# A change to a kernel

A Trainium2 kernel in Tile. Each change is traced through the code before it is run; then its result is given, and at the end why.

## The inputs

From the reference program:

~~~python
D_MODEL = 1024
BATCH = 1
SEQ = 1024
DEPTH = 1
EPS = 1e-6
A_HEAD_DIM = 64
A_HEADS_PER_GROUP = 4
A_GROUPS = ((128, 1), (512, 4), (2048, 16))
A_HEADS = A_HEADS_PER_GROUP * len(A_GROUPS)
A_WIDTH = A_HEADS * A_HEAD_DIM
A_OUT = A_HEADS_PER_GROUP * A_HEAD_DIM
A_ROT_DIM = A_HEAD_DIM // 4
A_ROPE_THETA = 500000.0
B_HEADS = 8
B_NOPE = 64
B_ROPE = 32
B_QK = B_NOPE + B_ROPE
B_V = 64
B_Q_RANK = 512
B_KV_RANK = 256
B_ROPE_THETA = 10000.0
B_BLOCK = 128
B_OUT = B_HEADS * B_V
D_FF = 4 * D_MODEL
IN_A = 3 * A_WIDTH
IN_B = B_Q_RANK + B_KV_RANK + B_ROPE
IN_G = 2 * D_MODEL
IN_TOTAL = IN_A + IN_B + IN_G
kernel_name = "hybrid_dilated_swa_mla_block"
_drawn_inputs = setup_inputs
def setup_inputs(seed: int = 0) -> dict:
    key = jax.random.key(seed)
    ks = jax.random.split(key, 18)
    f = jnp.float32
    def w(k, shape):
        return jax.random.normal(k, shape, f) * (shape[0] ** -0.5)
    def gain(k, n):
        return 1.0 + 0.05 * jax.random.normal(k, (n,), f)
    return {
        "x": jax.random.normal(ks[0], (BATCH, SEQ, D_MODEL), f),
        "norm_mix_pre": gain(ks[1], D_MODEL),
        "w_in": w(ks[2], (D_MODEL, IN_TOTAL)),
        "b_gate": 0.02 * jax.random.normal(ks[3], (IN_G,), f),
        "mla_q_norm": gain(ks[4], B_Q_RANK),
        "mla_w_uq": w(ks[5], (B_Q_RANK, B_HEADS * B_QK)),
        "mla_kv_norm": gain(ks[6], B_KV_RANK),
        "mla_w_ukv": w(ks[7], (B_KV_RANK, B_HEADS * (B_NOPE + B_V))),
        "w_o_a": w(ks[8], (A_OUT, D_MODEL)),
        "w_o_b": w(ks[9], (B_OUT, D_MODEL)),
        "w_out": w(ks[10], (D_MODEL, D_MODEL)),
        "norm_mix_post": gain(ks[11], D_MODEL),
        "norm_mlp_pre": gain(ks[12], D_MODEL),
        "w_ff1": w(ks[13], (D_MODEL, D_FF)),
        "w_ff2": w(ks[14], (D_FF, D_MODEL)),
        "norm_mlp_post": gain(ks[15], D_MODEL),
    }
def setup_inputs(seed=0):
    import zlib
    import numpy as np
    out = dict(_drawn_inputs(seed))
    spreads = {}
    factors = {'b_gate': 8.0}
    for name, (base, spread) in spreads.items():
        noise = np.random.default_rng([zlib.crc32(name.encode()), seed]).standard_normal(out[name].shape)
        drawn = base * np.exp(spread * noise) if base else spread * noise
        out[name] = __import__('jax').numpy.asarray(drawn.astype(out[name].dtype))
    for name, factor in factors.items():
        out[name] = (out[name] * factor).astype(out[name].dtype)
    return out
~~~

## The kernel

This version passes the check below. Parts that the changes do not touch are left out, as marked.

~~~python
from contextlib import ExitStack
from itertools import chain
import numpy as np
import concourse.bass as bass
import concourse.tile as tile
from concourse import mybir
from concourse.masks import make_identity
from concourse._compat import with_exitstack
F32 = mybir.dt.float32
F32R = mybir.dt.float32r
AF = mybir.ActivationFunctionType
ALU = mybir.AluOpType
AX = mybir.AxisListType
P = 128
S = 1024
D = 1024
KT = D // P
TT = S // P
# ... lines 19 to 24 left out
QR, KVR, ROPE = 512, 256, 32
BH, BQK, BV = 8, 96, 64
# ... lines 27 to 49 left out
def tile_hybrid_block(ctx: ExitStack, tc: tile.TileContext, a: dict):
    nc = tc.nc
    V, C, G, PE, SP = nc.vector, nc.scalar, nc.gpsimd, nc.tensor, nc.sync
    def pool(stack, name, side="left", **kw):
        return stack.enter_context(tc.tile_pool(name=name, bufs=1, side=side, reuse_waits="tile", **kw))
    def psum_pool(stack, name):
        return stack.enter_context(tc.tile_pool(name=name, bufs=1, space=bass.MemoryType.PSUM, reuse_waits="tile"))
    ctx.enter_context(tc.manual_schedule())
    const = pool(ctx, "const")
    dram = ctx.enter_context(tc.tile_pool(name="dram", bufs=1, space=bass.MemoryType.DRAM))
# ... lines 60 to 67 left out
    def bank(name, tag="n", bufs=None):
        return ps[0].tile([P, 512], F32, tag=tag, name=name, bufs=bufs or nbank[tag])
    def split(hi, lo, src, sub=None):
        C.copy(hi, src)
        (sub or V).tensor_sub(lo, src, f32(hi))
    def mm3(out, lhs, rhs, first, last):
        (lh, ll), (rh, rl) = lhs, rhs
        PE.matmul(out, lh, rh, start=first, stop=False)
        PE.matmul(out, lh, rl, start=False, stop=False)
        PE.matmul(out, ll, rh, start=False, stop=last)
    class Seven:
# ... lines 79 to 92 left out
        def times(self, out, u, name, b, first, last, cols=None):
            wh, wl = self.ops.pop((name, u)) if cols is None or cols[1] == 512 else self.ops[name, u]
            for k in range(4):
                c = slice(k * P, (k + 1) * P)
                bh, bl = self.b[b](k)
                if cols:
                    bh, bl = [x[:, slice(*cols)] for x in (bh, bl)]
                PE.matmul(out, wh[:, c], bh, start=first and k == 0, stop=False, skip_group_check=True)
                PE.matmul(out, wh[:, c], bl, start=False, stop=False, skip_group_check=True)
                PE.matmul(out, wl[:, c], bh, start=False, stop=k == 3, skip_group_check=True)
        def p1(self, u):
            z = bank("ps_z1", "n", self.n1)
            self.times(z, u, "a11", "b11", True, True)
            self.s1[u] = [z]
        def keep1(self, u):
            self.s1[u].append(self.work())
            C.copy(self.s1[u][1], self.s1[u][0])
        def p2(self, u):
            self.times(self.s1[u][0], u, "a12", "b21", False, True)
        def sums(self, u, new=None, eng=None):
            a11, _, a21, a22 = self.blocks(u)
# ... lines 114 to 121 left out
        def all_parts(self, u, x):
            if x:
                self.take(u, "a11", self.raw[u, 0][:, :512])
            s1, s2 = self.sums(u)
            yield
            self.sum_parts(u, s1, s2)
            yield
            if x:
                self.take(u, "a12", self.raw[u, 0][:, 512:])
            yield from self.late_parts(u, s2)
        def late_parts(self, u, s2, *eng):
# ... lines 133 to 136 left out
            yield
            self.take(u, "s3", s3, *eng)
            self.take(u, "s4", s4)
            yield
            self.take(u, "a22", a22)
            yield
        def unit(self, u, x, late=False):
# ... lines 144 to 147 left out
            zc, zb = bank("ps_zc", "b" if late else "c", self.nz), bank("ps_zb", "b", self.nz)
            if late:
                self.times(zc[:, :384], u, "s1", "t1", True, True, (0, 384))
# ... lines 151 to 153 left out
            yield
            if late:
                self.times(zc[:, 384:], u, "s1", "t1", False, True, (384, 512))
            else:
                self.times(zc, u, "s1", "t1", True, True)
# ... lines 159 to 163 left out
            yield
# ... lines 165 to 167 left out
            yield
            self.times(zc, u, "s4", "b22", False, True)
            V.tensor_add(u2, u2, zc)
            self.rest(u, 0, 1, u2)
            yield
# ... lines 173 to 175 left out
            yield
    HD = KT // 2
    gpre = const.tile([P, KT], F32, name="gpre")
    SP.dma_start(gpre, a["g_pre"])
    ident = const.tile([P, P], F32, name="ident")
    make_identity(nc, ident)
    mhalf = const.tile([P, TT], F32, name="mhalf")
    G.memset(mhalf, 0.5)
    C.activation(mhalf, mhalf, AF.Copy, scale=-1.0)
# ... lines 185 to 190 left out
    rq = const.tile([P, TT], F32, name="rq")
    r1 = const.tile([P, TT], F32, name="r1")
    r2 = const.tile([P, TT], F32, name="r2")
    kpe = const.tile([P, TT, ROPE], F32, name="kpe")
    def rsqrt(out, v):
        G.tensor_tensor(out, v, mhalf[:, :v.shape[1]], op=ALU.pow)
    vd = dram.tile([S, 6 * 192], F32, name="vd")
    rx = [dram.tile([192, S], F32, name=f"rx{i}") for i in range(2)]
    nx = dram.tile([1152, S], F32, name="nx")
    lat = [dram.tile([P, S], F32, name=f"lat{i}") for i in range(6)]
    st_oA, st_oB = ExitStack(), ExitStack()
    oA_pool = pool(st_oA, "oA", "right")
    oA = oA_pool.tile([P, 2, S], F32, name="oA")
    oA4 = [oA[:, i, c:c + 512] for i in range(2) for c in (0, 512)]
    st_x = ExitStack()
    X = {}
    def open_x(*names):
# ... lines 208 to 214 stand in the diff
    ptS = pool(st_p, "ptS")
    pwk = pool(st_p, "pwk")
    pop = pool(st_p, "pop")
    st_0 = ExitStack()
    p0 = pool(st_0, "p0", "right")
    xrow = [p0.tile([P, D], F32, name=f"xrow{t}") for t in range(TT)]
    rbc = p0.tile([P, 2, 512], F32, name="rbc")
    vos = oA.rearrange("p k t -> p (k t)")
    G.memset(vos[:, :1728], 1.0)
    def fetch_p(src):
        raw = praw.tile([P, 1024], F32, tag="raw", name="raw_p", bufs=4)[:, :src.shape[-1]]
        SP.dma_start(raw, src)
        return raw
    def op_p(src, sub=G):
        n = src.shape[-1]
        hi, lo = [pop.tile([P, 512], F32R, tag="op", name="op_p", bufs=17)[:, :n] for _ in range(2)]
        split(hi, lo, src, sub)
        return hi, lo
    def work_p():
        return oA4.pop() if last_unit else pwk.tile([P, 512], F32, tag="wk", name="wk", bufs=16)
    def tmp_p():
        return ptS.tile([P, 512], F32, tag="tS", name="tS_p", bufs=8)
    halves = [slice(0, 512), slice(512, S)]
# ... lines 238 to 243 left out
    def parts_v(i, m, eng=G):
        n = NV[i]
        raw = wv.pop((i, m))
        return [op_p(raw[:, c:c + n], e) for c, e in ((0, eng), (n, G))]
    row = lambda t: SP.dma_start(xrow[t], a["x"][t * P:(t + 1) * P, :])
    for k in range(KT):
        xraw.append([work_p() for _ in halves])
        for j, h in enumerate(halves):
            SP.dma_start(xraw[k][j], a["xT"][k * P:(k + 1) * P, h])
# ... lines 253 to 259 left out
    SP.dma_start(bgate, a["b_gate"])
    SP.dma_start(glat, a["g_lat"])
    ss = const.tile([P, TT], F32, name="ss")
    def square(t):
        if t % 2:
            C.activation(xrow[t], xrow[t], AF.Square, accum_out=ss[:, t:t + 1])
        else:
            V.tensor_tensor_reduce(out=xrow[t], in0=xrow[t], in1=xrow[t], scale=1.0, scalar=0.0,
                                   op0=ALU.mult, op1=ALU.add, accum_out=ss[:, t:t + 1])
    w1, w2 = [], []
    for k in range(KT):
        i, kk = divmod(k, HD)
        for j in range(2):
            hi, lo = X[QUARTER[i, j]]
            C.activation(hi[:, kk], xraw[k][j], AF.Copy, scale=gpre[:, k:k + 1])
# ... lines 275 to 284 left out
    def project(tiles, out, w, n):
        for k in range(KT):
            for t in tiles:
                hi, lo = X[QUARTER[k // HD, t // HD]]
                c = slice(t % HD * P, t % HD * P + P)
                mm3(out[t][:, :n], (hi[:, k % HD, c], lo[:, k % HD, c]), w[k], k == 0, k == KT - 1)
    def store_v(t, pp, i, scale):
        vo = vos[:, t % 3 * 576:t % 3 * 576 + 576]
        v4 = vo.rearrange("p (c u d) -> p c u d", c=3, u=3)
        C.activation(v4[:, :, 0:3:2, :], pp[:, :384].rearrange("p (c e d) -> p c e d", c=3, e=2), AF.Copy, scale=scale)
        SP.dma_start(vd[t * P:(t + 1) * P, i * 576:i * 576 + 576], vo)
    out1 = [bank("ps_v", tag, 2 if tag == "n" else 3) for tag in "nnbbbccc"]
# ... lines 297 to 303 left out
    for j in range(2):
        pr = bank("ps_r", "n", 2)
        for t in range(4):
            PE.transpose(pr[:, t * P:(t + 1) * P], r[:, 4 * j + t:4 * j + t + 1].to_broadcast([P, P]), ident)
        V.tensor_copy(rbc[:, j], pr)
    for t in range(2, TT):
        store_v(t, out1[t], 0, r[:, t:t + 1])
    out2 = {t: bank("ps_v", tag, 3) for t, tag in zip(range(4), "bbbc")}
    project(range(4), out2, w2, NV[1])
    for j in (1, 0):
# ... lines 314 to 316 left out
        for k in range(KT):
            hi, lo = X[QUARTER[k // HD, j]]
            split(hi[:, k % HD], lo[:, k % HD], xraw[k][j], G)
    st_0.close()
    open_x("t4", "t3", "t2")
    out2.update({t: bank("ps_v", tag, 2 if tag == "n" else 3) for t, tag in zip(range(4, TT), "nncc")})
    project(range(4, TT), out2, w2, NV[1])
    def store_2(t, scale):
        store_v(t, out2[t], 1, scale)
        C.activation(kpe[:, t, :], out2[t][:, 384:416], AF.Copy, scale=scale)
    NU = 17
    proj = Seven(lambda u, e: fetch_p(a["w_p"][2 * u + e]), {n: (lambda k, n=n: (X[n][0][:, k], X[n][1][:, k]))
                  for n in ("b11", "b21", "b22", "t1", "t2", "t3", "t4")},
# ... lines 330 to 333 left out
    for kk in range(HD):
        (b11, b12), (b21, b22) = [xraw[k] for k in (kk, kk + HD)]
        t1 = tmp_p()
# ... lines 337 to 361 left out
    done, leave = {}, []
    def put(u, e, j, z):
        tok = halves[j]
# ... lines 365 to 381 left out
        if u < 6:
            n = (2 * (u - 2) + e) * P
            SP.dma_start(nx[n:n + P, tok], z)
        elif u < 9:
            i = min(u - 6, 1)
            if u < 8 and e == j:
                C.activation(sums[i][j], z, AF.Square)
            else:
                s_ = work_p()
                C.activation(s_, z, AF.Square)
                G.tensor_add(sums[i][j], sums[i][j], s_)
            n = 2 * (u - 6) + e
            V.tensor_scalar(z, z, glat[:, n:n + 1], None, op0=ALU.mult)
            SP.dma_start(lat[n][:, tok], z)
        else:
            if last_unit:
                leave.append((zg[2 * (u - 9) + e][:, tok], z))
            else:
                SP.dma_start(zg[2 * (u - 9) + e][:, tok], z)
    def put_first(u, z):
        o = work_p()
        C.copy(o, z)
        put(u, 0, 0, o)
    proj.work, proj.first, proj.rest = work_p, put_first, put
    def mean_square(i, rank, out):
        pp = bank("ps_st", "c", 3)
        for t in range(TT):
            PE.matmul(pp[:, t:t + 1], sums[i][t // 4][:, t % 4 * P:t % 4 * P + P], ones, start=True, stop=True)
            yield
        V.tensor_scalar(out, pp[:, :TT], 1.0 / rank, EPS, op0=ALU.mult, op1=ALU.add)
# ... lines 412 to 415 left out
    for _ in proj.all_parts(0, False):
# ... lines 417 to 419 left out
    for u in range(NU):
# ... lines 421 to 425 left out
        for _ in proj.unit(u, u >= 2):
            next(more, None)
            for _ in range(2):
# ... lines 429 to 431 left out
        if u == 9:
            stats = chain(mean_square(0, KVR, rkv), mean_square(1, QR, rq))
# ... lines 434 to 440 left out
    pb = pool(stB, "pb", "right")
    stA = ExitStack()
    pqk = pool(stA, "pqk", "right")
    pa = pool(stA, "pa", "right")
    pmask = pool(stA, "pmask", "right")
    stR = ExitStack()
    pr_ = pool(stR, "pr", "right")
    st_w = ExitStack()
    pw = pool(st_w, "pw")
# ... lines 450 to 453 left out
    def fetch(src, rp=pw, bufs=4):
        raw = rp.tile([P, 1024], F32, tag="raw", name="raw", bufs=bufs)
        m = src.shape[-1]
        SP.dma_start(raw[:, :m], src)
        return raw[:, :m]
    def parts(raw, tag="W", size=768, bufs=8, sub=G):
        m = raw.shape[-1]
        hi = pw.tile([P, size], F32R, tag=tag, name=f"{tag}h", bufs=bufs)
        lo = pw.tile([P, size], F32R, tag=tag, name=f"{tag}l", bufs=bufs)
        split(hi[:, :m], lo[:, :m], raw, sub)
        return hi, lo
    def parts_g(raw, sub=G):
        return parts(raw, "wg", 1024, 4, sub)
# ... lines 467 to 475 left out
    def load_qk(j, g):
        for s_, (d, tag) in enumerate(((QT, "Q"), (KTt, "K"))):
            t_ = pqk.tile([HA + 1, S], F32, tag=tag, name=tag, bufs=5)
            d[j, g] = t_
            u = 6 * j + 3 * s_ + g
            for i in range(2):
                SP.dma_start(t_[8 * i:8 * i + 8], rx[i][8 * u:8 * u + 8])
            SP.dma_start(t_[16:HA], nx[48 * u:48 * u + 48])
        soon.append(lambda: G.memset(KTt[j, g][HA:HA + 1], -1.0))
    def load_v(g, pr):
        t_ = pa.tile([P, TT, 192], F32, tag="v", name="v", bufs=3)
        vt[g, pr] = t_
        c = (2 * g + pr) * 192
        src = vd[:, c:c + 192]
        if g == 0:
            SP.dma_start(t_, src.rearrange("(b p) c -> p b c", p=P))
        elif g == 1:
            src = src.rearrange("(h p d) c -> p d h c", h=2, d=4)
            for d in range(4):
                SP.dma_start(t_[:, 2 * d:2 * d + 2], src[:, d])
        else:
            SP.dma_start(t_, src.rearrange("(p b) c -> p b c", b=TT))
# ... lines 498 to 517 stand in the diff
        (V.tensor_copy if j or g else C.copy)(qh, QT[j, g][0:HA])
        C.copy(kh, KTt[j, g][0:HA])
        return qh, kh
    w_uq = [fetch(a["w_uq"][:, k * 768:k * 768 + 768]) for k in range(4)]
    fetch_q(0)
    madd, padd, p01 = [pmask.tile([P, n], F32, name=f"mask{i}") for i, n in enumerate((256, P, P))]
    ropes = p1.tile([P, S], F32, name="ropes")
    cb, sb = [ropes[:, c:c + 256].rearrange("p (t c) -> p t c", t=TT) for c in (0, 256)]
    r_ = [ropes[:, c:c + 128].rearrange("p (t c) -> p t c", c=32) for c in (512, 640, 768, 896)]
    spare = [r_[:2], r_[2:]]
    SP.dma_start(madd, a["band_add"])
    load_qk(0, 1)
    fetch_q(1)
    SP.dma_start(cb, a["cos_b"])
    SP.dma_start(sb, a["sin_b"])
    load_qk(0, 2)
    for t_, n in ((padd, "par_add"), (p01, "par_01")):
        SP.dma_start(t_, a[n])
    mgs = [pa.tile([P, 256], F32, name=f"mg{i}") for i in range(2)]
    for x in mgs:
        G.memset(x, 0.0)
    wuq = [parts(x) for x in w_uq[:2]]
    first = rounded(0, 0)
    wuq += [parts(x) for x in w_uq[2:]]
    qps = [parts_q(0)]
    while soon:
        soon.pop(0)()
    chores += [lambda: load_v(0, 0), lambda: load_qk(1, 0), lambda: load_v(1, 0), lambda: load_v(2, 0), lambda: load_qk(1, 1)]
    chores += [lambda x=x: SP.dma_start(*x) for x in leave]
# ... lines 547 to 556 left out
    def maxima(j, g, b0, qh, kh):
        n = 2 if g < 2 else 4
        pm = bank("ps_m").rearrange("p (b c) -> p b c", b=n)
        todo = []
        for b in range(b0, b0 + n):
# ... lines 562 to 567 left out
            PE.matmul(dst, tokens(qh, g, b), rhs, start=True, stop=True)
            todo.append((b, dst, mask, hi - lo))
        for b, dst, mask, m in todo:
            junk = pa.tile([P, 256], F32, tag="junk", name="junk", bufs=1)
            V.tensor_tensor_reduce(out=junk[:, :m], in0=dst, in1=mask, scale=1.0, scalar=-BIG,
                                   op0=ALU.add, op1=ALU.max, accum_out=mgs[(3 * j + g) % 2][:, 32 * b:32 * b + 1])
    def shift_a(j, g):
        row = QT[j, 0][HA:HA + 1]
        for hf in range(2):
            pm = bank("ps_mT")
            PE.transpose(pm[:, :P], mgs[(3 * j + g) % 2][:, hf * P:hf * P + P], ident)
            for b in range(4):
                src = pm[32 * b:32 * b + 1, :P]
                if g == 0:
                    C.copy(row[:, (hf * 4 + b) * P:(hf * 4 + b + 1) * P], src)
# ... lines 583 to 588 left out
    def rows(j, g):
        SP.dma_start(QT[j, g][HA:HA + 1], QT[j, 0][HA:HA + 1])
    def shifts(j):
        for g in range(3):
            for n, b in enumerate(range(0, TT, 2 if g < 2 else 4)):
                if n == 0:
                    now = near.pop()
# ... lines 596 to 600 left out
                yield 500 if j else 800
        yield 800
# ... lines 603 to 605 left out
        yield 2000
    def attend_a(j):
        pr, e = divmod(j, 2)
# ... lines 609 to 612 left out
        def pv(g, b, rhs, out, bk):
            PE.matmul(out, vt[g, pr][:, b, e * 64:e * 64 + P], rhs, start=bk not in seen, stop=False, skip_group_check=True)
            seen.add(bk)
        def keep_band(pt, f0, f1):
            for q in range(4):
                c0, c1 = max(f0, q * P), min(f1, (q + 1) * P)
                o, s_ = c0 - q * P, -1 if q % 2 else 1
                G.affine_select(out=pt[:, c0:c1], in_=pt[:, c0:c1], compare_op=ALU.is_ge, fill=0.0, base=s_ * o,
                                pattern=[[s_, c1 - c0]], channel_multiplier=-s_)
        def scores(g, b0):
            pq = bank("ps_sA")
            pt = pa.tile([P, 512], F32, tag="pA", name="pA", bufs=4)
            q, k = QT[j, g], KTt[j, g]
            if g < 2:
                n = TT if g == 0 else 2
                for b in (b0, b0 + 1):
                    lo, hi = band(b if g == 0 else b % 2, n)
                    o = (b % 2) * 256
                    PE.matmul(pq[:, o + lo:o + hi], tokens(k, g, b), other(q, g, b), start=True, stop=True)
                f0 = band(b0 if g == 0 else 0, n)[0]
                f1 = 256 + band(b0 + 1 if g == 0 else 1, n)[1]
                C.activation(pt[:, f0:f1], pq[:, f0:f1], AF.Exp, scale=A_SCALE)
                keep_band(pt, f0, f1)
                return pt
            for b in range(b0, b0 + 4):
                o = (b % 4) * P
                PE.matmul(pq[:, o:o + P], tokens(k, g, b), tokens(q, g, b), start=True, stop=True)
            C.activation(pt, pq, AF.Exp, scale=A_SCALE)
            pt4 = pt.rearrange("p (b c) -> p b c", b=4)
            V.scalar_tensor_tensor(pt4, pt4, BIG, p01.unsqueeze(1).to_broadcast([P, 4, P]), op0=ALU.min, op1=ALU.mult)
# ... lines 643 to 663 left out
        for g, b0 in [(g, b) for g in range(2) for b in range(0, TT, 2)] + [(2, 0), (2, 4)]:
            late.append((g, b0, scores(g, b0)))
            yield 350
            if len(late) > 2:
                values(*late.pop(0))
        for l in late:
            yield 420
            values(*l)
        mine, its = (slice(0, 64), slice(64, 128)) if e == 0 else (slice(64, 128), slice(0, 64))
        back = lambda x: x.rearrange("p (i k) -> p k i", k=2)
        po2 = po.rearrange("p (k i) -> p k i", k=2)
        C.copy(back(oA[mine, pr]), po2[mine])
        if e == 0:
            Lp[0] = pw.tile([P, 1024], F32, tag="raw", name="Lp", bufs=4)
        V.tensor_copy(back(Lp[0][mine]), po2[its])
        if e == 1:
            L = Lp[0]
            def norm(c):
                n = slice(c, c + P)
                V.reciprocal(L[:, n], L[:, n])
                G.tensor_mul(oA[:, pr, n], oA[:, pr, n], L[:, n])
            chores.extend(lambda c=c: norm(c) for c in range(0, S, P))
    Lp = [None]
    kvh = pkv.tile([P, 2, S], F32R, name="kvh")
    kvl = pkv.tile([P, 2, S], F32R, name="kvl")
    def rope_b(v, c, s, n):
        t1, t2 = spare[0]
        spare.reverse()
        G.tensor_mul(t1, v, c)
        G.tensor_mul(t2[:, :, 0:16], v[:, :, 16:32], s[:, :, 0:16])
        G.tensor_mul(t2[:, :, 16:32], v[:, :, 0:16], s[:, :, 16:32])
        G.tensor_add(v, t1, t2)
# ... lines 696 to 732 stand in the diff
        for hf in range(2):
            take = keys_b(0, hf)
# ... lines 735 to 746 stand in the diff
        yield 1300
        for b in range(NB):
            values_b(0, b, "n")
            yield 420
    ups = Filler(query_steps())
    def latents_kv():
        raws = [fetch(lat[i]) for i in range(2)]
        def times_r(j):
            pr = bank("ps_r")
            for t in range(4):
                PE.transpose(pr[:, t * P:(t + 1) * P], rkv[:, 4 * j + t:4 * j + t + 1].to_broadcast([P, P]), ident)
            for i in range(2):
                V.tensor_mul(raws[i][:, halves[j]], raws[i][:, halves[j]], pr)
        chores.extend(lambda j=j: times_r(j) for j in range(2))
        chores.extend(lambda i=i: split(kvh[:, i], kvl[:, i], raws[i], G) for i in range(2))
    NR = BQK + 1
    stK = ExitStack()
    KTh, KTl, QTh, QTl, mxp = [], [], [], [], []
    toks = halves
    wu = []
    def open_b():
        pk_ = pool(stK, "pk")
        mxp.append(pk_)
        for n, d, q in (("KTh", KTh, 2), ("KTl", KTl, 2), ("QTh", QTh, 1), ("QTl", QTl, 1)):
            d += [pk_.tile([NR, S], F32R, name=f"{n}{i}") for i in range(q)]
        for t_, x in [(KTh[0], -1.0), (KTh[1], -1.0), (KTl[0], 0.0), (KTl[1], 0.0), (QTl[0], 0.0)]:
            chores.append(lambda t_=t_, x=x: G.memset(f32(t_[96:97]), x))
    def third_b():
        pk_ = pool(stK, "pk3")
        for n, d in (("QTh", QTh), ("QTl", QTl)):
            d.append(pk_.tile([NR, S], F32R, name=f"{n}1"))
        G.memset(f32(QTl[1][96:97]), 0.0)
        for n, d, x in (("KTh", KTh, -1.0), ("KTl", KTl, 0.0)):
            d.append(pk_.tile([NR, S], F32R, name=f"{n}2"))
            G.memset(f32(d[2][96:97]), x)
    vB, vpool = {}, []
    def keys_b(pr, hf, tag="d"):
        tok = slice(hf * 512, hf * 512 + 512)
        pp = bank("ps_kB", tag)
        for k in range(2):
            o = slice(k * 512 + pr * P, k * 512 + pr * P + P)
            mm3(pp, (wu[0][0][:, o], wu[0][1][:, o]), (kvh[:, k, tok], kvl[:, k, tok]), k == 0, k == 1)
        def take(e):
# ... lines 790 to 802 stand in the diff
            mx[h] = mxp[0].tile([P, 2, TT], F32, tag="mx", name="mx", bufs=2)
        for hf in range(2):
            pq = bank("ps_mB", "d")
            PE.matmul(pq, QTh[h % 2][0:BQK, t * P:(t + 1) * P],
                      KTh[h % 3][0:BQK, hf * 512:hf * 512 + 512], start=True, stop=True)
            V.reduce_max(mx[h][:, hf, t:t + 1], pq, axis=AX.X)
        if t % 4 == 3:
            c = slice(t - 3, t + 1)
            V.tensor_max(mx[h][:, 0, c], mx[h][:, 0, c], mx[h][:, 1, c])
    def shift_b(h, hf):
        pq = bank("ps_mBT", "d")
        PE.transpose(pq[0:4, 0:P], mx[h][:, 0, hf * 4:hf * 4 + 4], ident)
        mT = ropes[0:4, hf * P:hf * P + P]
        C.copy(mT, pq[0:4, 0:P])
        row = ropes[96:97, toks[hf]]
        SP.dma_start(row.rearrange("o (b p) -> o b p", b=4), mT)
        return lambda: C.copy(QTh[h % 2][96:97, toks[hf]], row)
    def kpe_b(hf):
        pq = bank("ps_kpe", "d")
        for t in range(4):
            PE.transpose(pq[0:ROPE, t * P:t * P + P], kpe[:, 4 * hf + t, :], ident)
        split(KTh[0][64:96, toks[hf]], KTl[0][64:96, toks[hf]], pq[0:ROPE])
        for x in (KTh, KTl):
            V.tensor_copy(x[1][64:96, toks[hf]], f32(x[0][64:96, toks[hf]]))
    def first_b():
        yield 0
        yield 0
        for t in range(TT):
            max_b(0, t)
            yield 0
        yield 0
        put = [shift_b(0, hf) for hf in range(2)]
        yield 0
        for x in put:
            x()
        yield 0
    def values_b(bt, b, tag="d"):
        pp = bank("ps_vB", tag)
        for k in range(2):
            o = slice(k * 512 + bt * 256, k * 512 + bt * 256 + 256)
            tok = slice(b * P, (b + 1) * P)
            mm3(pp[:, :256], (kvh[:, k, tok], kvl[:, k, tok]), (wu[1][0][:, o], wu[1][1][:, o]), k == 0, k == 1)
        for u in range(2):
            i, bufs = (0, 2 * NB) if (b < NB if bt == 0 else u == 1 and 0 < b <= NB) else (1, 24 - 2 * NB)
            vtile = vpool[i].tile([P, 2, 192], F32R, tag="vB", name=f"vB_{bt}_{b}_{u}", bufs=bufs)
# ... lines 848 to 851 left out
            src = pp[:, u * 128:u * 128 + 128].rearrange("p (e d) -> p e d", e=2)
            split(dst[:, 0], dst[:, 1], src)
    open_b()
    near = [first]
    for ns in shifts(0):
        ups.run(ns)
        if soon:
            soon.pop(0)()
        elif chores:
            chores.pop(0)()
    for j in range(NJ):
# ... lines 863 to 869 left out
        for i, ns in enumerate(attend_a(j)):
# ... lines 871 to 881 left out
            if soon:
                soon.pop(0)()
            elif chores and (j < 2 or i % 2 and 2 * j - 4 < i < 10):
                chores.pop(0)()
# ... lines 886 to 898 left out
    oB = oB_pool.tile([P, 4, S], F32, name="oB")
# ... lines 900 to 902 left out
    def scores_b(h, b, hf, on_act, sub=G):
        ks, qs = slice(b * P, (b + 1) * P), slice(hf * 512, hf * 512 + 512)
        pq = bank("ps_sB", "s", 2)
        mm3(pq, (KTh[h % 3][:, ks], KTl[h % 3][:, ks]), (QTh[h % 2][:, qs], QTl[h % 2][:, qs]), True, True)
# ... lines 907 to 909 left out
        C.activation(pf, pq, AF.Exp, scale=B_SCALE)
        if on_act:
            C.copy(ph, pf)
# ... lines 913 to 916 left out
    def end_b(h, hf, po):
        c = slice(hf * 512, hf * 512 + 512)
        mine, its = (slice(0, 64), slice(64, 128)) if h % 2 == 0 else (slice(64, 128), slice(0, 64))
        if h % 2 == 0 and hf == 0:
            LpB[h // 2] = pw.tile([P, 1024], F32, tag="raw", name="LpB", bufs=4)
        C.copy(oB[mine, h // 2, c], po[mine])
        V.tensor_copy(LpB[h // 2][mine, c], po[its])
    def norm_b(pr, c, n=P, rows=slice(0, P)):
        c = slice(c * n, c * n + n)
        V.reciprocal(LpB[pr][rows, c], LpB[pr][rows, c])
        if rows.stop == P:
            V.tensor_mul(oB[:, pr, c], oB[:, pr, c], LpB[pr][:, c])
    LpB, pos, take = {}, {}, {}
    late, rows_b = [], []
    def values_times(h, b, hf, ph, pl):
        if b == 0:
            pos[h, hf] = bank("ps_oB", "o", 2)
        o = slice((h % 2) * 64, (h % 2) * 64 + P)
        vtile = vB[h // 2, b]
        mm3(pos[h, hf], (vtile[:, 0, o], vtile[:, 1, o]), (ph, pl), b == 0, b == TT - 1)
# ... lines 937 to 940 left out
    def parts_out(i, src, hi, lo):
        oh[i], ol[i] = hi, lo
        split(hi, lo, src)
    def halves_out(i, src):
        for hf in range(2):
            hi, lo = [pw.tile([P, 768], F32R, tag="W", name="ohw", bufs=8)[:, :512] for _ in range(2)]
            parts_out((i, hf), src[:, hf * 512:hf * 512 + 512], hi, lo)
    def wg_out(i, steps):
        wg = [pw.tile([P, 1024], F32R, tag="wg", name="ohg", bufs=4) for _ in range(2)]
        steps.append(lambda: parts_out(2 + i, oB[:, i], *wg))
    LAST = (11, 13, 14, 15)
    for h in range(BH):
        odd = h % 2
        side = [[] for _ in range(2 * TT)]
        first = 5 if odd else 3
        if h + 1 < BH:
            for hf in range(2):
                if odd:
                    side[2 * hf].append(lambda hf=hf: take.__setitem__(hf, keys_b((h + 1) // 2, hf)))
# ... lines 960 to 965 stand in the diff
            for t in range(TT):
                side[first + t].append(lambda t=t: max_b(h + 1, t))
        else:
            wg_out(1, side[6])
            side[8].append(lambda: halves_out(4, oB[:, 2]))
            side[0].append(lambda: w_o.append(fetch(a["w_o"][0])))
            side[3].append(lambda: w_o.append(parts(w_o.pop())))
            side[4].append(lambda: w_o.append(fetch(a["w_o"][1])))
            side[13].append(lambda: w_o.append(parts(w_o.pop())))
            for c in range(TT):
                side[3 + c + c // 3].append(lambda c=c: norm_b(3, c, rows=slice(0, 64)))
        if h == 5:
            wg_out(0, side[5])
        if h == 6:
            for i in range(2):
                side[2 * i].append(lambda i=i: parts_out(i, oA[:, i], kvh[:, i], kvl[:, i]))
        if h == 0:
            for i, d in enumerate((KTh, KTl)):
                side[7 + 4 * i].append(lambda d=d: C.copy(d[2][64:96], f32(d[0][64:96])))
            for b in range(NB, TT):
                side[b - NB].append(lambda b=b: values_b(0, b))
            for c in range(TT):
                side[TT + c].append(lambda: chores.pop(0)())
        if h == 2:
            for b in range(TT):
                side[2 * b + 1].append(lambda b=b: values_b(1, b))
        if h > 1:
            if not odd:
                for c in range(5):
                    side[11 + c].append(lambda c=c: norm_b(h // 2 - 1, c))
            else:
                for c in range(5, TT):
                    side[(c - 4 if h == 7 else c + 8)].append(lambda c=c: norm_b((h - 2) // 2, c))
        for i in range(2 * TT):
            b, hf = divmod(i, 2)
            on_act = first <= i < first + TT if h + 1 < BH else i % 2
            late.append((h, b, hf) + scores_b(h, b, hf, on_act, V if h == BH - 1 and i in LAST else G))
            for f in side[i]:
                f()
            if len(late) > 3:
                values_times(*late.pop(0))
    for l in late:
        values_times(*l)
    for c in range(4):
        n = slice(c * 256, c * 256 + 256)
# ... lines 1011 to 1020 left out
    last_h = pg.tile([P, S], F32R, name="last_h")
    last_l = pg.tile([P, S], F32R, name="last_l")
    oh[5], ol[5] = last_h, last_l
    def signal(f, hf):
        tok = slice(hf * 512, hf * 512 + 512)
        sg = []
        for i in range(2):
            s_ = pg.tile([P, 512], F32, tag="sg", name="sg", bufs=12)
            SP.dma_start(s_, zg[2 * f + i][:, tok])
            sg.append(s_)
        return sg
    def sigmoids(f):
        for hf in range(2):
            for i, s_ in enumerate(sgs[f, hf]):
                C.activation(s_, s_, AF.Sigmoid, bias=bgate[:, i * KT + f:i * KT + f + 1])
    def parts_w(raw):
        hi, lo = [pg.tile([P, 768], F32R, tag="wo", name="wog", bufs=4) for _ in range(2)]
        split(hi, lo, raw, G)
# ... lines 1039 to 1041 left out
    for c in range(4):
        n = slice(c * 256, c * 256 + 256)
        split(last_h[:, n], last_l[:, n], oB[:, 3, n], G)
# ... lines 1045 to 1049 left out
    acth = act_pool.tile([P, KT, S], F32R, name="acth")
    actl = act_pool.tile([P, KT, S], F32R, name="actl")
    st_wo = ExitStack()
    pwo = pool(st_wo, "pwo", "right")
    def parts_o(raw, p, bufs, sub=G):
        hi = p.tile([P, 1024], F32R, tag="wo", name="woh", bufs=bufs)
        lo = p.tile([P, 1024], F32R, tag="wo", name="wol", bufs=bufs)
        split(hi, lo, raw, sub)
        return [(hi[:, :512], lo[:, :512]), (hi[:, 512:], lo[:, 512:])]
    def product(pp, f, hf, ks, w, first, last):
        tok = slice(hf * 512, hf * 512 + 512)
        for k in ks:
            c = slice(k * P, (k + 1) * P)
            o = (oh[k, hf], ol[k, hf]) if k == 4 else (oh[k][:, tok], ol[k][:, tok])
            mm3(pp, (w[0][:, c], w[1][:, c]), o, k == first, k == last)
    def mix(f, hf, pa_, pb_):
        tok = slice(hf * 512, hf * 512 + 512)
        sg = sgs.pop((f, hf))
        for i, pp in enumerate((pa_, pb_)):
            V.tensor_mul(sg[i], pp, sg[i])
        V.tensor_add(sg[0], sg[0], sg[1])
        C.copy(acth[:, f, tok], sg[0])
        G.tensor_sub(actl[:, f, tok], sg[0], f32(acth[:, f, tok]))
    wo = []
    pend = []
    def finish(f, w, pp):
        for hf in range(2):
            product(pp[hf][1], f, hf, range(5, 6), w, 2, 5)
            mix(f, hf, *pp[hf])
    raw_o = {f: fetch(a["w_o"][f]) for f in (2,)}
    for f in range(KT):
# ... lines 1081 to 1087 left out
        pp = [[bank("ps_o", "n", 8) for _ in range(2)] for _ in range(2)]
        for hf in range(2):
            product(pp[hf][0], f, hf, range(2), w_o[f], 0, 1)
        for hf in range(2):
# ... lines 1092 to 1115 left out
    def fetch_f(src, p=None, tag="raw", bufs=4):
        raw = (p or pq_).tile([P, 1024], F32, tag=tag, name="raw_f", bufs=bufs)
        SP.dma_start(raw, src)
        return raw
    def op_parts(src, sub=G):
# ... lines 1121 to 1136 left out
    def out_mm(nh, t, w):
        tok = slice(t * P, (t + 1) * P)
        pp = bank("ps_mix", "n", 4)
# ... lines 1140 to 1150 left out
        o = po_.tile([P, 512], F32, tag="o2", name="o2", bufs=1)
# ... lines 1152 to 1155 left out
        C.activation(junk(), xts[t], AF.Square, accum_out=sq[:, 2, s1])
# ... lines 1157 to 1164 left out
    def keep(t, src, i0=0):
        todo = [(slice(i * HD, i * HD + HD), slice(t * P, (t + 1) * P), src[i]) for i in range(i0, 2)]
        for k, tok, x in todo:
# ... lines 1168 to 1172 left out
    for t in range(TT):
        pp = out_mm(0, t, wo)
# ... lines 1175 to 1178 left out
        C.activation(pp, pp, AF.Square, accum_out=sq[:, 0, t:t + 1])
# ... lines 1180 to 1191 left out
    def half(i, j):
        tok = slice(j * 512, j * 512 + 512)
# ... lines 1194 to 1196 left out
        V.scalar_tensor_tensor(o, z, 0.0, z, op0=ALU.max, op1=ALU.mult)
# ... lines 1198 to 1220 left out
    def spread(t, src, t3, r11, r21, low):
        b = t - HD
        tk, tok = slice(b * P, (b + 1) * P), slice(t * P, (t + 1) * P)
        p22 = src[1]
        t1, t2 = [sq4(tmp()) for _ in range(2)]
# ... lines 1226 to 1318 left out
        (b11, b12), (b21, b22) = [(r_[:, :512], r_[:, 512:]) for r_ in (rw[c, 2 * p], rw[c, 2 * p + 1])]
# ... lines 1320 to 1325 left out
        (s1, s2), (t1, t2) = ts[c, p], tt[c, p]
# ... lines 1327 to 1351 left out
        src = [parts_2(c, n, p) for p in range(len(CHUNKS[c]))]
# ... lines 1353 to 1374 left out
        for i, _ in enumerate(ff1.unit(f, x, f == 0)):
# ... lines 1376 to 1394 left out
    def product_2(c, n, b, py, first=True):
        for p in range(len(CHUNKS[c])):
            (lh, ll), (rh, rl) = ops2[c, n, p]
            col = slice(b * P, (b + 1) * P)
            out = py[:, (b % 2) * 512:(b % 2) * 512 + 512]
            for l, r_, e in ((lh, rh, 0), (lh, rl, 1), (ll, rh, 2)):
                PE.matmul(out, l[:, col], r_, start=first and p == 0 and e == 0, stop=p == len(CHUNKS[c]) - 1 and e == 2,
# ... lines 1402 to 1404 left out
    def end_sum(t, y, h=None):
        j = p2_.tile([P, D], F32, tag="junk", name="j2")
        c = slice(0, D) if h is None else slice(h * 512, h * 512 + 512)
        C.activation(j[:, c], y[:, c], AF.Square, accum_out=sf[:, h or 0, t:t + 1])
    def end_scale(t):
        s1 = slice(t, t + 1)
# ... lines 1411 to 1414 left out
    def end_gain(t, *engs):
        yg[t] = p2_.tile([P, D], F32, tag="rw", name="yg", bufs=4)
        for eng, c in zip(engs, halves if len(engs) > 1 else [whole]):
            eng.tensor_mul(yg[t][:, c], ys[t][:, c], gain[:, c])
    def end_store(t, c):
        y = ys[t][:, c]
        V.scalar_tensor_tensor(y, yg[t][:, c], sf[:, 2, t:t + 1], hres[t][:, c], op0=ALU.mult, op1=ALU.add)
        SP.dma_start(a["out"][t * P:(t + 1) * P, c], y)
# ... lines 1423 to 1425 left out
    def parts_u(c, j):
        n = slice(j * 512, j * 512 + 512)
        uo[j] = [op_parts(ru[c, i][:, n], V) for i in range(2)]
    def parts_w2(c):
        for i in range(2):
            for nh in range(2):
                x = rw[c, i][:, nh * 512:nh * 512 + 512]
                hi, lo = [p2_.tile([P, 512], F32R, tag="opw", name="oph", bufs=NOW) for _ in range(2)]
                split(hi, lo, x, G)
                wo2[i, nh] = hi, lo
    for i, (c, n) in enumerate(steps2):
# ... lines 1437 to 1440 left out
        for j in range(2):
# ... lines 1442 to 1450 left out
            else:
                C.copy(acc, py2)
# ... lines 1453 to 1455 left out
        if last:
# ... lines 1457 to 1472 left out
            if n in (7, 4):
                for t in range(4) if n == 7 else range(4, TT):
                    hres[t] = fetch_f(hd[t], *((pq_, "x" if t < 2 else "raw") if t < 4 else (p2_, "ru")))
    whole, halves = slice(0, D), [slice(0, 512), slice(512, D)]
    ys = [R23[:, b] for b in range(HD)] + [R47[:, b] for b in range(HD)]
    for t in range(TT):
        col = slice(t % HD * P, t % HD * P + P)
        py = wide("ps_y", bufs=4)
        for nh in range(2):
            ns = slice(nh * 512, nh * 512 + 512)
            for i in range(2):
                uh, ul = uo[t // HD][i]
                mm3(py[:, ns], (uh[:, col], ul[:, col]), wo2[i, nh], i == 0, i == 1)
# ... lines 1486 to 1489 left out
        else:
            end_store(t - 2, whole)
            for nh in range(2):
                V.tensor_add(ys[t][:, halves[nh]], ys[t][:, halves[nh]], py[:, halves[nh]])
                end_sum(t, ys[t], nh)
            end_gain(t, G, V)
        if 1 < t < TT - 1:
            end_store(t - 2, whole)
        end_scale(t)
    for t in (TT - 2, TT - 1):
        for n in halves:
            end_store(t, n)
    for st in (st_2, st_w2, st_s, st_q, st_ps):
        st.close()
def _tables():
    pos = np.arange(S, dtype=np.float32)
    def cs(theta, rot):
        half = rot // 2
        inv = np.float32(theta) ** (-(np.arange(half, dtype=np.float32) * np.float32(2.0) / np.float32(rot)))
        ang = (pos[:, None] * inv.astype(np.float32)[None, :]).astype(np.float64)
        c, s = np.cos(ang).astype(np.float32), np.sin(ang).astype(np.float32)
# ... lines 1511 to 1517 stand in the diff
    band = (c - p >= 0) & (c - p <= 128)
# ... lines 1519 to 1525 stand in the diff
    }
def _kmajor(w, n):
    k, m = w.shape
    return np.ascontiguousarray(w.reshape(k // P, P, m // n, n).transpose(2, 1, 0, 3).reshape(m // n, P, (k // P) * n))
def _layout(i):
    x = i["x"][0]
    w_in = i["w_in"]
    col = lambda v: np.ascontiguousarray(v.reshape(-1, P).T)
    o = 2304
    cols = np.arange(w_in.shape[1])
    base = [s * 768 + (g * 4 + j) * HA for j in range(NJ) for s in range(2) for g in range(3)]
    x1, x2, rest = [np.concatenate([cols[b + c:b + e] for b in base]) for c, e in ((0, 8), (8, 16), (16, HA))]
    units = []
    for c in range(2):
        for n, xs in enumerate((x1, x2)):
            m = 1024 + (2 * c + n) * 32
            units += [xs[96 * c:96 * c + 96], rest[m:m + 32]]
    units.append(rest[:1024])
# ... lines 1544 to 1549 stand in the diff
    out = {
        "x": x, "xT": x.T, "g_pre": col(i["norm_mix_pre"]), "b_gate": col(i["b_gate"]),
        "w_v1": _kmajor(w_in[:, 1536:1920], 384)[0],
# ... lines 1553 to 1559 stand in the diff
        "g_post": i["norm_mix_post"], "g_mlp": i["norm_mlp_pre"], "g_last": i["norm_mlp_post"],
        "w_ff1": _kmajor(i["w_ff1"], P), "w_ff2": i["w_ff2"],
    }
    out.update(_tables())
    return {k: np.ascontiguousarray(v) for k, v in out.items()}
def kernel(**inputs):
    import concourse.bacc as _bacc
    from concourse.bass_utils import run_bass_kernel_spmd as _run
    nc = _bacc.Bacc("TRN2", target_bir_lowering=False, num_devices=1, dynamic_dma_scratch_size=1024)
    arrays, aps = {}, {}
    for name, v in _layout({k: np.asarray(v) for k, v in inputs.items()}).items():
        arrays[f"in_{name}"] = v
        aps[name] = nc.dram_tensor(f"in_{name}", v.shape, mybir.dt.from_np(v.dtype), kind="ExternalInput").ap()
    aps["out"] = nc.dram_tensor("out_0", (S, D), F32, kind="ExternalOutput").ap()
    with tile.TileContext(nc) as tc:
        tile_hybrid_block(tc, aps)
    res = _run(nc, [arrays], core_ids=[0])
    return res.results[0]["out_0"].reshape(1, S, D)
~~~

## The check

Each version is built for the chip and then run in the instruction-level simulator with its race detector on. The run must end, and the outputs must be finite and agree with the reference within bounds. A version can fail by a data race, a semaphore race, a deadlock, NaN or inf, wrong values, a read of memory that it has not written, or a refusal by the build. The simulator fills memory that was never written with NaN and refuses most reads of bytes that still belong to an earlier tile. Tile gives a tile its slot at its first write; tiles of one tag take their slots in the order in which the code first writes them, while other ready work may be reordered; a deadlock over slots is found when the kernel is built.

## Change 1, to the kernel above

~~~diff
--- before.py
+++ after.py
@@ -208,7 +208,7 @@
         for n in names:
             px_ = pool(st_x, f"x_{n}", "right")
             X[n] = [px_.tile([P, HD, 512], F32R, name=f"x_{n}{c}") for c in "hl"]
-    open_x("b22", "b21", "t1", "b11")
+    open_x("b11", "t1", "b21", "b22")
     QUARTER = {(0, 0): "b11", (0, 1): "t1", (1, 0): "b21", (1, 1): "b22"}
     st_p = ExitStack()
     praw = pool(st_p, "praw")
@@ -498,20 +498,27 @@
     chores, soon = [], []
     load_qk(0, 0)
     q_raw = {}
-    Qtok = pb.tile([P, TT, BH * BQK], F32, name="Qtok")
+    qd = [dram.tile([P, S], F32, name=f"qd{i}") for i in range(6)]
+    def stage():
+        return pb.tile([P, S], F32, tag="q", name="stage", bufs=2)
     def fetch_q(i):
-        if i < 2:
-            q_raw[i] = [pa.tile([P, 512], F32, tag="pA", name="q_raw", bufs=4) for _ in range(2)]
-        else:
-            o = (3072, 4608)[i - 2]
-            q_raw[i] = [Qtok.rearrange("p t c -> p (t c)")[:, o + c:o + c + 512] for c in (0, 512)]
+        raw = stage().rearrange("p (k t) -> p k t", k=4)
+        c = slice(i * 256, (i + 1) * 256)
         for k in range(4):
-            SP.dma_start(q_raw[i][k // 2][:, k % 2 * 256:k % 2 * 256 + 256], lat[2 + k][:, i * 256:(i + 1) * 256])
+            SP.dma_start(raw[:, k], lat[2 + k][:, c])
+        table = pa.tile([P, 2, 256], F32, tag="rt", name="rot_b", bufs=2)
+        SP.dma_start(table, a["rot_b"][:, :, c])
+        q_raw[i] = raw, table
     def parts_q(i):
-        qp = [pw.tile([P, 1024], F32R, tag="wg", name="qp", bufs=4) for _ in range(2)]
-        for c, src in zip(halves, q_raw.pop(i)):
-            split(qp[0][:, c], qp[1][:, c], src, G if i else V)
-        return [x.rearrange("p (k t) -> p k t", k=4) for x in qp]
+        pr = bank("ps_r")
+        for t in range(2):
+            PE.transpose(pr[:, t * P:(t + 1) * P], rq[:, 2 * i + t:2 * i + t + 1].to_broadcast([P, P]), ident)
+        raw, table = q_raw.pop(i)
+        qp = [pw.tile([P, 1024], F32R, tag="wg", name="qp", bufs=4).rearrange("p (k t) -> p k t", k=4) for _ in range(2)]
+        for c in (slice(0, 2), slice(2, 4)):
+            V.tensor_mul(raw[:, c], raw[:, c], pr[:, :256].unsqueeze(1).to_broadcast([P, 2, 256]))
+            split(qp[0][:, c], qp[1][:, c], raw[:, c], G if i else V)
+        return qp[0], qp[1], table
     def rounded(j, g):
         qh = pr_.tile([HA, S], F32R, tag="qh", name="qh", bufs=2)
         kh = pr_.tile([HA, S], F32R, tag="kh", name="kh", bufs=2)
@@ -696,37 +703,48 @@
     NB = 5
     ready = []
     def query_steps():
-        bc = lambda x, t: x[:, t, :].unsqueeze(1).to_broadcast([P, 4, 32])
-        def four(t, c):
-            qh, ql = qps[t // 2]
-            o = t % 2 * P
-            pp = bank("ps_uq", "d", 2)
-            for k in range(4):
-                w = [x[:, c * 384:c * 384 + 384] for x in wuq[k]]
-                mm3(pp[:, :384], (qh[:, k, o:o + P], ql[:, k, o:o + P]), w, k == 0, k == 3)
-                if k < 3:
-                    yield 480
-            q = Qtok[:, t, c * 384:(c + 1) * 384]
-            C.activation(q, pp[:, :384], AF.Copy, scale=rq[:, t:t + 1])
-            rope_b(q.rearrange("p (h d) -> p h d", d=BQK)[:, :, 64:96], bc(cb, t), bc(sb, t), 4)
-            yield 480
+        done = []
+        def two(i, n):
+            qh, ql, table = qps[i]
+            pp = bank("ps_uq", "d", 2).rearrange("p (f t) -> p f t", f=2)
+            for e in range(2):
+                c = slice((2 * n + e) * P, (2 * n + e + 1) * P)
+                for k in range(4):
+                    mm3(pp[:, e], [x[:, c] for x in wuq[k]], (qh[:, k], ql[:, k]), k == 0, k == 3)
+                    if k == 1:
+                        while done:
+                            done.pop(0)()
+                    if e == 0 or k < 3:
+                        yield 320
+            o = pa.tile([P, 2, 256], F32, tag="qs", name="qs", bufs=4)
+            if n:
+                C.copy(o, pp)
+            else:
+                o2 = pa.tile([P, 2, 256], F32, tag="qs", name="qs", bufs=4)
+                for x, y in ((o, 0), (o2, 1)):
+                    V.tensor_mul(x, pp, table[:, y].unsqueeze(1).to_broadcast([P, 2, 256]))
+                G.tensor_sub(o[:, 0], o[:, 0], o2[:, 1])
+                G.tensor_add(o[:, 1], o[:, 1], o2[:, 0])
+            for e in range(2):
+                done.append(lambda e=e: SP.dma_start(qd[2 * n + e][:, i * 256:(i + 1) * 256], o[:, e]))
+            yield 320
         def rope_k(n):
             rope_b(kpe[:, 4 * n:4 * n + 4], cb[:, 4 * n:4 * n + 4], sb[:, 4 * n:4 * n + 4], 4)
-        for t in range(TT):
-            i = t // 2
-            if t % 2 == 0 and i < 3:
+        for i in range(4):
+            if i < 3:
                 qps.append(parts_q(i + 1))
-            if t % 2 == 0 and i < 2:
+            if i < 2:
                 fetch_q(i + 2)
-            if t in (4, 5):
-                rope_k(t - 4)
-            if t == 5:
+                rope_k(i)
+            if i == 2:
                 wu.append(fetch(a["w_uk"]))
-            if t == 6:
+            if i == 3:
                 wu.append(fetch(a["w_uv"]))
                 wu[0] = parts_g(wu[0])
-            for c in range(2 if t < 6 else 1):
-                yield from four(t, c)
+            for n in range(3 if i < 2 else 2):
+                yield from two(i, n)
+        yield from two(2, 2)
+        load_q(0)
         for hf in range(2):
             kpe_b(hf)
             yield 430
@@ -735,12 +753,12 @@
             take(0)
             yield 1280
             take(1)
-        yield from four(6, 1)
-        queries_b(0, 0)
-        yield 430
-        yield from four(7, 1)
-        queries_b(0, 1)
-        yield 430
+        for hf in range(2):
+            queries_b(0, hf)
+        yield from two(3, 2)
+        while done:
+            done.pop(0)()
+        load_q(1)
         ready.append(True)
         yield 840
         wu[1] = parts_g(wu[1])
@@ -790,13 +808,17 @@
             i = (2 * pr + e) % 3
             split(KTh[i][0:64, tok], KTl[i][0:64, tok], pp[e * 64:e * 64 + 64])
         return take
+    qst = {}
+    def load_q(h):
+        qst[h] = stage()
+        p0_ = h % 2 * 64
+        SP.dma_start(qst[h][0:64], qd[2 + h // 2][p0_:p0_ + 64])
+        for i in range(2):
+            SP.dma_start(qst[h][64 + 16 * i:80 + 16 * i], qd[i][16 * h:16 * h + 16])
     def queries_b(h, hf):
         e = h % 2
         tok = slice(hf * 512, hf * 512 + 512)
-        pq = bank("ps_qB", "d")
-        for t in range(4):
-            PE.transpose(pq[0:BQK, t * P:(t + 1) * P], Qtok[:, hf * 4 + t, h * BQK:(h + 1) * BQK], ident)
-        split(QTh[e][0:BQK, tok], QTl[e][0:BQK, tok], pq[0:BQK])
+        split(QTh[e][0:BQK, tok], QTl[e][0:BQK, tok], qst[h][0:BQK, tok])
     mx = {}
     def max_b(h, t):
         if t == 0:
@@ -960,6 +982,8 @@
                     for e in range(2):
                         side[2 * hf + e].append(lambda hf=hf, e=e: take[hf](e))
                 side[3 * odd + hf].append(lambda hf=hf: queries_b(h + 1, hf))
+            if h + 2 < BH:
+                side[8].append(lambda: load_q(h + 2))
                 i = first + 5 + 3 * hf
                 side[i].append(lambda hf=hf: rows_b.append(shift_b(h + 1, hf)))
                 side[min(i + 3, 15)].append(lambda: rows_b.pop(0)())
@@ -1511,7 +1535,8 @@
         lay = lambda x: np.ascontiguousarray(x.reshape(TT, P, rot).transpose(1, 0, 2))
         return c, s, lay(np.concatenate([c, c], 1)), lay(np.concatenate([-s, s], 1))
     ca, sa = cs(500000.0, 16)[:2]
-    _, _, cb, sb = cs(10000.0, ROPE)
+    c_, s_, cb, sb = cs(10000.0, ROPE)
+    rot_b = np.stack([np.tile(x.T, (BH, 1)) for x in (c_, s_)], 1)
     rot = np.stack([np.tile(x.T, (P // 8, 1)) for x in (ca, sa)])
     rot[0, 96:], rot[1, 96:] = 1, 0
     p, c = np.arange(P)[:, None], np.arange(256)[None, :]
@@ -1519,7 +1544,7 @@
     par = (np.arange(P)[:, None] - np.arange(P)[None, :]) % 2 == 0
     f = np.float32
     return {
-        "rot_a": rot, "cos_b": cb, "sin_b": sb,
+        "rot_a": rot, "rot_b": rot_b, "cos_b": cb, "sin_b": sb,
         "band_add": np.where(band, f(0), f(NEG)).astype(f),
         "par_add": np.where(par, f(0), f(NEG)).astype(f),
         "par_01": par.astype(f),
@@ -1544,6 +1569,8 @@
     units += [cols[o + QR:o + QR + KVR], cols[o:o + QR]]
     for f in range(KT):
         units += [cols[3104 + c * D + f * P:][:P] for c in range(2)]
+    q_cols = np.arange(BH * BQK).reshape(BH, BQK)
+    q_cols = np.concatenate([q_cols[:, c].ravel() for c in (slice(64, 80), slice(80, 96), slice(0, 64))])
     ukv = i["mla_w_ukv"].reshape(KVR, BH, 128)
     w_o = np.concatenate([_kmajor(i["w_o_a"], P), _kmajor(i["w_o_b"], P)], 2)
     wout = i["w_out"].reshape(KT // 2, 2, P, 2, 512).transpose(3, 0, 2, 1, 4).reshape(2, KT // 2, P, 1024)
@@ -1553,7 +1580,7 @@
         "w_v2": _kmajor(np.concatenate([w_in[:, 1920:2304], w_in[:, o + QR + KVR:3104]], 1), 416)[0],
         "w_p": _kmajor(w_in[:, np.concatenate(units)], P),
         "g_lat": col(np.concatenate([i["mla_kv_norm"], i["mla_q_norm"]])),
-        "w_uq": _kmajor(i["mla_w_uq"], 768)[0],
+        "w_uq": _kmajor(i["mla_w_uq"][:, q_cols], 768)[0],
         "w_uk": _kmajor(ukv[:, :, :64].reshape(KVR, 512), 512)[0],
         "w_uv": _kmajor(ukv[:, :, 64:].reshape(KVR, 512), 512)[0],
         "w_o": w_o, "w_out": wout,
~~~

### Trace

1. The hunks in order.
   - `open_x("b11", "t1", "b21", "b22")`: order of four right-side pools in SBUF.
   - `Qtok` (8·768·4 = 24576 B per partition) goes. DRAM `qd[0..5]` of [128, 1024], `stage()` (tag "q", 2 slots of 4096 B in `pb`) and tag "rt" (2 × 2048 B in `pa`) come. `parts_q` uses bank "ps_r" and still takes "wg" (4 slots).
   - `query_steps`: `four` becomes `two(i, n)`, with tag "qs" (4 × 2048 B) and bank "ps_uq"; `done` holds the DMA writes to `qd`.
   - The tail: `two(2, 2)`, `load_q(0)`, keys, queries, `two(3, 2)`, `load_q(1)`.
   - `load_q` is new; `queries_b` reads `qst[h]`.
   - The side schedule: two lines inserted ahead of `i = first + 5 + 3 * hf`.
   - Host: `rot_b`, `q_cols`, permuted `w_uq`.

2. `open_x` order. `QUARTER` and all uses go by name, and every pool is [P, 4, 512] × 2, so only addresses move. Closes.

3. Space. Removed: 24576 B. Added: 8192 ("q") + 4096 ("rt") + 8192 ("qs") = 20480 B. The sum falls by 4096 B while `pa` and `pb` are both open. Closes.

4. Does the column permutation match? `q_cols` gives 128 columns of dims 64..79 (16 per head), 128 of dims 80..95, then 512 of dims 0..63. `two(i, n)` takes chunks 2n and 2n+1, so n=0 gives the rope halves and n=1,2 the other dims, two heads per chunk. `load_q(h)` for h=5 reads `qd[4][64:128]` into rows 0..63, `qd[0][80:96]` into 64..79 and `qd[1][80:96]` into 80..95. That is 96 rows in the old order. Closes.

5. Rope. `rot_b` is `x.T` (16, 1024) tiled by 8 and stacked on axis 1: [128, 2, 1024]. `o = pp*cos` and `o2 = pp*sin`; `o[:,0] -= o2[:,1]` and `o[:,1] += o2[:,0]`: x1c − x2s and x2c + x1s, which is what tables [c, c] and [−s, s] gave. GpSimd reads `o` and `o2`, both SBUF. `V.tensor_mul(x, pp, table...)` has one PSUM input, within the PSUM page's limit of one for a VectorE instruction. Closes.

6. Bank use in `two`. `pp` holds e=0 in columns 0..255 and e=1 in 256..511. Group e=1 starts only after group e=0 has ended (k = 3). Per the Trainium skill (PSUM), a starting matmul clears the bits of the bank and not its data, so the finished e=0 sums survive. Closes.

7. Are all `qd` bytes written before `load_q(0)` reads them? Head 0 needs `qd[0]`, `qd[1]`, `qd[2]`, from n=0 and n=1 of i=0..3. The DMAs of `two(3, 1)` sit in `done`; `two(2, 2)` pops them at k == 1, before `load_q(0)`. `load_q(1)` follows another `while done`. Heads 4..7 need n=2: `two(2, 2)` is flushed in `two(3, 2)`, and that one by the final `while done`. Closes.

8. Slots of "q". Order: fetch 0, 1, 2, 3, then load 0, 1, 2... `fetch_q(2)` follows `parts_q(0)`; `fetch_q(3)` follows `parts_q(1)`; `load_q(0)` follows `parts_q(2)`. `load_q(2)` at `side[8]` of h=0 follows `queries_b(0, *)`. Closes.

9. Slots of "wg". At i=3, `wu[0] = parts_g(wu[0])` wants two of four slots. `qps[2]` and `qps[3]` hold all four, and `two(2, 2)`, which reads `qps[2]`, comes after the loop. So the ScalarE copy into `wu[0]` waits for matmuls written about 16 steps of 320 later. Between them other matmuls may wait on later ScalarE work, such as `C.activation(pt, pq, AF.Exp...)`. Whether that closes a cycle depends on whether the schedule lets other ready ScalarE work go ahead of the waiting copy, and on `Filler` and the interleaving, which are left out. A possible deadlock, not settled by the printed lines.

10. The side-schedule hunk by indentation. Before, `i = first + 5 + 3 * hf` and the next two lines stood at 16 spaces, in `for hf in range(2)`. The inserted `if h + 2 < BH:` stands at 12 spaces, so it ends the `for hf` loop; the three following lines, still at 16, become the body of the `if`. Python accepts this. They run once per h, after the loop, with hf = 1.

11. By hand. h=0: first=3, i = 3+5+3 = 11; `side[11]` gets `shift_b(1, 1)` and `side[14]` the pop. There is no `shift_b(1, 0)`. h=1: first=5, i=13, `shift_b(2, 1)`, pop at min(16, 15) = 15. h=5: `shift_b(6, 1)`. h=6: 8 < 8 is false, so head 7 gets no shift at all. Pushes and pops still balance, so no list runs empty.

12. Who else writes row 96 of `QTh[1]`, columns 0..511? `shift_b` returns `C.copy(QTh[h % 2][96:97, toks[hf]], row)`, the writer just lost. `third_b` creates `QTh[1]` and memsets only `QTl[1][96:97]`, then `KTh[2]` and `KTl[2]` at row 96. `open_b` memsets no `QTh`. `queries_b` writes rows `0:BQK`, that is 0..95. `first_b` calls `shift_b(0, hf)`, which reaches `QTh[0]` only. None of the printed lines writes these bytes.

13. First reader. `max_b(1, t)` reads `QTh[1][0:BQK]`, so it misses row 96. `scores_b(1, 0, 0)` runs `mm3` with `QTh[h % 2][:, qs]`, all NR = 97 rows, columns 0..511, so row 96 is read. The tile is new in pool "pk3", and its other rows are written, so the tile owns a slot; the 2 KiB of row 96 were never written under it. They hold either the simulator's NaN fill or an earlier tile's data, which the simulator refuses to have read.

14. Later effects. Heads 2, 4 and 6 would use head 0's shift in the first half of `QTh[0]`, and head 7 head 5's shift in the second half. A shift common to numerator and denominator largely cancels, so these matter less. They come after step 13 in any case.

15. Weighing. The row-96 fault is certain on every schedule: the writer was dropped by the indentation and the matmul of head 1 must read the row. The "wg" wait of step 9 would show at the build and so earlier, but it is only possible on what is printed. The first certain failure is a read of unwritten bytes. The forecast is that the version fails on that read.

Verdict before the run: it reads memory that it has not written, or goes out of bounds (chance of passing: 3 in 100).

### Result

The version deadlocked.

~~~text
DeadlockException: Deadlock detected!
Tile wgh_4455 (needed by I-4457, InstTensorCopy from kernel.py::71) is waiting for a slot of tag 'wg' of pool 'pw' (bufs=4); all of that tag's slots are held by qp_3867, qp_3868, qp_4248, qp_4249.
Tile ps_sA_4541 (needed by I-4543, InstMatmult from kernel.py::638) is waiting for a slot of tag 'n' of pool 'psA' (bufs=4); all of that tag's slots are held by ps_mT_4518, ps_mT_4524, ps_sA_4467, ps_sA_4494.
Tile Q_4600 (needed by I-4601, InstDMACopy from kernel.py::482) is waiting for a slot of tag 'Q' (without tag= or offset=, a tile's tag is its name) of pool 'pqk' (bufs=5); all of that tag's slots are held by Q_3763, Q_4088, Q_4183, Q_4269, Q_4503.
If the tiles on a line above must be live at the same time, raise bufs= for their tag or give some of them another tag.
  line 1601, in kernel: with tile.TileContext(nc) as tc:
~~~

## Trying a fix

Step 9 found this: `wgh_4455` is the hi part of `wu[0]`, and the four `qp` holders are `qps[2]` and `qps[3]`. A repair must place `two(2, 2)` before that request and still flush `done`. Steps 10 to 13's indentation slip is mended too.

~~~diff
--- before.py
+++ after.py
@@ -742,7 +742,8 @@
                 wu.append(fetch(a["w_uv"]))
                 wu[0] = parts_g(wu[0])
-            for n in range(3 if i < 2 else 2):
+            for n in range(3 if i < 3 else 2):
                 yield from two(i, n)
-        yield from two(2, 2)
+        while done:
+            done.pop(0)()
         load_q(0)
         for hf in range(2):
@@ -983,9 +984,9 @@
                         side[2 * hf + e].append(lambda hf=hf, e=e: take[hf](e))
                 side[3 * odd + hf].append(lambda hf=hf: queries_b(h + 1, hf))
-            if h + 2 < BH:
-                side[8].append(lambda: load_q(h + 2))
                 i = first + 5 + 3 * hf
                 side[i].append(lambda hf=hf: rows_b.append(shift_b(h + 1, hf)))
                 side[min(i + 3, 15)].append(lambda: rows_b.pop(0)())
+            if h + 2 < BH:
+                side[8].append(lambda: load_q(h + 2))
             for t in range(TT):
                 side[first + t].append(lambda t=t: max_b(h + 1, t))
~~~

With `two(2, 2)` inside the loop, `qps[2]` has its last reader before `wu[0]` asks for "wg". That request comes after nine calls of 2560, at 23040, the old kernel's step count. The new flush issues the writes of `two(3, 1)` before `load_q(0)`. Both halves of every head's shift row are written again. The remaining risk is a wait on the in-order queue of `SP`, or on "raw", in left-out interleaving; a pass is likely. Chance of passing: 77 in 100.

The patched version passed the check.

The patched version passed; it was not run on a chip. The pass agrees with the slot cause, but no run tested the side-schedule hunk alone. The fault is cured by giving up part of the postponement: `two(2, 2)` again precedes `two(3, 0)` and `two(3, 1)`; head 0's keys come after it in both versions. The "must" of the try is too strict: more "wg" slots would be another place, at 4096 B each; the room is not printed.

## Why change 1 failed

A tag's slots go out in the written order of first writes, so a request must come after the last readers of enough held tiles, or nothing those readers wait for may stand behind it. The old code kept to this: at t = 6 both `four` calls of t = 4 and t = 5 were done, so `qps[2]` was free. The mis-indented block breaks another rule: a row that a matmul reads needs a writer.

The trace in hindsight. Step 9 found the shortage and then ended: "A possible deadlock, not settled by the printed lines." It left open whether ScalarE might run later ready work past the waiting copy, without using the printed `ctx.enter_context(tc.manual_schedule())`, whose name points to written order, though what it does is not printed. It also did not count the banks: `scores` takes one "n" bank per call and empties it through a ScalarE `AF.Exp`, so a few attention calls inside the 16 yields can help to use up the slots. In the message two of the four are held by `ps_sA` and two by `ps_mT` of `shift_a`, whose printed branch also empties the bank on ScalarE, by `C.copy`; its other branches and the interleaving are left out.

Step 15 then ranked a run-time fault above one that it had itself noted would show at the build.

Steps 10 to 13, on the mis-indented `if h + 2 < BH:`, agree with the printed code, but the failing version was never simulated, so no run showed that fault. The patched version puts the shifts back inside `for hf in range(2)`. The recounted figures of steps 3, 4, 8 and 11 hold.

To carry over. When a change postpones the last reader of a tile, list every later first write of that tile's tag that now precedes the reader in the code. If the slots are full there, follow the waiting engine's queue to see whether that reader's engine needs anything behind it.
